# A change to a kernel

A Trainium2 kernel in raw Bass. Each change is traced through the code before it is run; then its result is given, and at the end why.

## The inputs

From the reference program:

~~~python
D_MODEL = 2048
BATCH = 1
SEQ = 256
DEPTH = 1
GRID_W = 64
MIX_WIDTH = D_MODEL
CONV_WIDTH = MIX_WIDTH // 2
NA_HEADS = 16
NA_HEAD_DIM = (MIX_WIDTH - CONV_WIDTH) // NA_HEADS
NA_WIDTH = NA_HEADS * NA_HEAD_DIM
CONV_KERNEL = 31
WIN_ROWS_MAX = 8
WIN_COLS = 16
D_FF = 4 * D_MODEL
IN_COLS = 2 * CONV_WIDTH + 3 * NA_WIDTH
RMS_EPS = 1e-6
LN_EPS = 1e-5
NEG_INF = -1e30
MLA_HEADS = 16
Q_LORA = 512
KV_LORA = 512
QK_NOPE = 128
QK_ROPE = 64
V_HEAD = 128
QK_HEAD = QK_NOPE + QK_ROPE
ROPE_THETA = 10000.0
Q_BLOCK = 128
SGU_WIDTH = D_MODEL
SGU_GROUPS = 8
SGU_GROUP_DIM = SGU_WIDTH // SGU_GROUPS
CHUNK = 128
PEER_HEADS = 8
N_KEYS = 128
N_EXPERTS = N_KEYS * N_KEYS
PEER_TOPK = 16
KEY_DIM = 128
TOKEN_BLOCK = 128
EPS = 1e-6
OFF_CQ = Q_LORA
OFF_CKV = OFF_CQ + KV_LORA
OFF_KPE = OFF_CKV + QK_ROPE
OFF_SGU = OFF_KPE + 2 * SGU_WIDTH
IN_COLS_2 = OFF_SGU + 2 * D_MODEL
_drawn_inputs = setup_inputs
def setup_inputs(seed=0):
    out = dict(first_inputs(seed))
    for name, value in second_inputs(seed + 1).items():
        if name != "x":
            out[name + "_2"] = value
    return out
def setup_inputs(seed=0):
    import zlib
    import numpy as np
    out = dict(_drawn_inputs(seed))
    spreads = {}
    factors = {'b_dw': 3.148,
     'conv_ln_b': 4.581,
     'rpb': 6.706,
     'g_norm1_2': 2.685,
     'g_q_a_2': 8.0,
     'g_kv_a_2': 5.564,
     'sgu_ln_g_2': 5.312,
     'sgu_ln_b_2': 26.381,
     'b_spatial_2': 3.853,
     'b_gate_2': 22.818,
     'g_norm2_2': 8.0}
    for name, (base, spread) in spreads.items():
        noise = np.random.default_rng([zlib.crc32(name.encode()), seed]).standard_normal(out[name].shape)
        drawn = base * np.exp(spread * noise) if base else spread * noise
        out[name] = __import__('jax').numpy.asarray(drawn.astype(out[name].dtype))
    for name, factor in factors.items():
        out[name] = (out[name] * factor).astype(out[name].dtype)
    return out
~~~

## The kernel

This version passes the check below. Parts that the changes do not touch are left out, as marked.

~~~python
from contextlib import ExitStack
import concourse.bass as bass
import numpy as np
from concourse import mybir
F32 = mybir.dt.float32
F32R = mybir.dt.float32r
I32 = mybir.dt.int32
U32 = mybir.dt.uint32
U8 = mybir.dt.uint8
ACT = mybir.ActivationFunctionType
ALU = mybir.AluOpType
AX = mybir.AxisListType
# ... lines 13 to 17 left out
CW = D // 2
CC = CW // P
TAPS = 31
PADT = T + TAPS - 1
HEADS, HD = 16, 64
# ... lines 23 to 27 left out
QK = NOPE + ROPE
# ... lines 29 to 41 left out
VECS = [("pre_mix_g", DC), ("pre_mlp_g", DC), ("g_norm1_2", DC), ("g_norm2_2", DC), ("conv_ln_g", CC),
        ("conv_ln_b", CC), ("b_dw", CC), ("g_q_a_2", LC), ("g_kv_a_2", LC), ("b_spatial_2", GROUPS)]
# ... lines 44 to 63 left out
class Steps:
    def __init__(self, eng, sem, start=0):
        self.eng, self.sem, self.start, self.n = eng, sem, start, 0
    def __call__(self, instruction):
        instruction.then_inc(self.sem, 1)
        self.n += 1
        self.eng.wait_ge(self.sem, self.start + self.n)
    def all(self, *instructions):
        for instruction in instructions:
            instruction.then_inc(self.sem, 1)
        self.n += len(instructions)
        self.eng.wait_ge(self.sem, self.start + self.n)
class Core:
    def __init__(self, nc, ctx):
# ... lines 78 to 88 left out
        self.small = sb("small", [P, 64])
# ... lines 90 to 102 left out
        self.factor = self.small[:, 40:42]
# ... lines 104 to 113 left out
    def v(self, name, chunk=0, n=1):
        return self.vec[:, VEC_AT[name] + chunk:VEC_AT[name] + chunk + n]
# ... lines 116 to 123 left out
    def clear(self, pool, old):
# ... lines 125 to 129 left out
        self.nc.gpsimd.memset(self.small[:, 63:64], 0.0).then_inc(self.old_cleared, 1)
# ... lines 131 to 215 left out
def dense(core, name, n, source, evacuate, nexts, w=512, dve_slab=None, before=None,
          act_tile=None, dve_tile=None, act_slab=None, pool_part=None, after_slab=None, pe_slab=None, block=None, p0=0):
    nc, base, outs = core.nc, core.tiles, core.outs
    split = core.ahead
    core.ahead = 1 if nexts is not None else 0
# ... lines 221 to 324 left out
def rms_factor(nc, dve, step, ms, out, tmp, width, eps, mean_ready, rooted, k):
    nc.vector.tensor_scalar(ms, ms, 1.0 / width, eps, ALU.mult, ALU.add).then_inc(mean_ready, 1)
    dve.wait_ge(rooted, k)
    step(nc.vector.reciprocal(out, tmp))
# ... lines 329 to 332 left out
def newton_root(nc, step, ms, out, tmp):
    step(nc.vector.reciprocal(out, tmp))
# ... lines 335 to 340 left out
def residual_tile_stage(core, block, branch, eps, gain_name, junk, nexts=None, evacuate=None, next_w=512):
    nc, base, outs, x = core.nc, core.tiles, core.outs, core.x
    core.ahead = 1
    ms, rf, tmp, parts, parts_x = (core.small[:, a:b] for a, b in ((0, 2), (2, 4), (4, 6), (16, 24), (24, 32)))
# ... lines 345 to 347 left out
    core.x_added = (x_ready, 2 * 4)
# ... lines 349 to 398 left out
    def _(act):
        def high(q):
            for c in range(4 * q, 4 * q + 4):
                act.wait_ge(x_turned, c + 5)
                nc.scalar.activation(core.th[:, c, :], bank(c), ACT.Copy, scale=gain(c)).then_inc(x_high, 1)
        def high_first(half):
            o = slice(half * P, (half + 1) * P)
            for c in range(4):
                act.wait_ge(x_turned, 4 * half + c + 1)
                nc.scalar.activation(core.th[:, c, o], bank(c)[:, o], ACT.Copy, scale=gain(c)).then_inc(x_high, 1)
# ... lines 409 to 444 left out
    def _(dve):
        step = Steps(dve, steps)
# ... lines 447 to 457 left out
        def add(q, halves=range(NH)):
# ... lines 459 to 504 left out
def mlp_stage(core, block, w_up, w_down, gain_row, gains, total, gained, nexts, scratch, junk, old):
    nc, base, outs = core.nc, core.tiles - 1, core.outs - 1
    parts = core.small[:, 16:24]
# ... lines 508 to 510 left out
    done, core.ahead, LAST = RING + core.ahead, 1, QUARTERS - 1
# ... lines 512 to 515 left out
    with ExitStack() as local:
        core.local = local
# ... lines 518 to 567 left out
        def _(act):
            def read_out(q, n):
                tile = q * (2 * NT) + (base + n)
                act.wait_ge(core.slabs_used, tile * RING + (RING + 2))
                for half in range(NH):
                    nc.scalar.activation(relu[:, n % 2, half, :], core.ps[:, 2 * (n % 2) + half, :],
                                         ACT.Relu, scale=core.factor[:, half:half + 1]).then_inc(core.outs_free, 1)
# ... lines 575 to 601 left out
            nc.scalar.activation(core.small[:, 60:61], core.ident[:, 0:1], ACT.Sqrt)
# ... lines 603 to 614 left out
        def _(dve):
            nc.vector.memset(core.small[:, 62:63], 0.0).then_inc(f_low, 2)
# ... lines 617 to 628 left out
            def scale(n):
# ... lines 630 to 638 left out
            def others(q, done=0, last=False):
                for n in range(1, 2 * NT):
                    for i in range(RING):
# ... lines 642 to 647 left out
                        if last and i == 1 and n > NT:
                            scale(n - 1 - NT)
# ... lines 650 to 674 left out
    def gain(dve, half):
        dve.wait_ge(last_read, half + 1)
        if half:
            nc.vector.memset(core.small[:, 62:63], 0.0).then_inc(core.outs_free, 2)
# ... lines 679 to 686 left out
def load_biases(sp, rpb, bias, biases_in, n):
# ... lines 688 to 690 left out
                  [[1, GRID_W], [(2 * WR - 1) * (2 * WC - 1), HEADS], [1, GRID_W]])
    dst = bias[r * GRID_W:(r + 1) * GRID_W, :, half, k * GRID_W:(k + 1) * GRID_W]
    sp.dma_start(dst, src).then_inc(biases_in[half], 16)
IN_TILES, MIX_TILES, PAIR_TILES = 10, 14, 8
EVEN_BY_ACT = 10
IN_SLABS, MIX_SLABS = IN_TILES * RING, MIX_TILES * RING
TAPS_FROM, TAPS_EACH = 8, 10
def mixing_slab(s):
    if s < IN_SLABS:
        return s // RING, s % RING
    j = s - IN_SLABS
    if j < 8:
        return IN_TILES + j // 2 % 2, 2 * (j // 4) + j % 2
    return IN_TILES + j // RING, j % RING
def last_mixing_slab(t):
    return max(s for s in range(MIX_SLABS) if mixing_slab(s)[0] == t)
def mixing_source(w_in, w_out, s):
    t, r = mixing_slab(s)
    if t < PAIR_TILES:
        at = (0 if t < 4 else 2 * CW) + t % 4 * T
        return tile_view(w_in, at, T)(r), tile_view(w_in, at + CW, T)(r)
    if t < IN_TILES:
        return tile_view(w_in, 4 * CW + (t - 8) * 512)(r)
    return tile_view(w_out, (t - IN_TILES) * 512)(r)
def mixing_stage(core, block, ins, nexts, b):
    nc, base, outs, x = core.nc, core.tiles, core.outs, core.x
    w_in, w_out, rpb, gain_row = (ins[n][0] for n in ("w_in", "w_out", "rpb", "post_mix_g"))
    core.ahead = 1
    const_in, gain_rows_in, rows_in, taps_in, rows_turned, rows_copied, taps_turned, taps_copied = core.new(
        "const_in", "first_rows_in", "rows_in", "taps_in", "rows_turned", "rows_copied", "taps_turned", "taps_copied")
    table_in, = core.new("table_in")
    x_in = core.new(*[f"x_in_{q}" for q in range(4)])
    x_turned, x_high, x_low, x_sums, mean_ready, x_rooted, factored = core.new(
        "x_turned", "x_high", "x_low", "x_sums", "mean_ready", "x_rooted", "factor_steps")
    ms, tmp, x_parts = core.small[:, 0:2], core.small[:, 4:6], core.small[:, 24:32]
    scale, side = HD ** -0.5, (TAPS - 1) // 2
    (upper_biases_in, lower_biases_in, windows_made, gates_ready, pads, ones_in, gated_turned, gated_laid, taps) = core.new(
        "upper_biases_in", "lower_biases_in", "windows_made", "gates_ready", "pads", "ones_in", "gated_turned", "gated_laid",
        "taps_done")
    (mean, centred, squared, var, var_in, rooted, normed, sig, affine, silu, c_high, c_low, stat_steps) = core.new(
        "mean", "centred", "squared", "var", "var_in", "rooted", "normed", "sigmoid", "affine", "silu_ready", "conv_high",
        "conv_low", "stat_steps")
    (qk_turned, qk_laid, scored, masked, exps, inverted, evened, evened_act, probs_turned, probs_laid, mixed, a_high, a_low) = core.new(
        "qk_turned", "qk_laid", "scored", "masks_and_peaks", "exps_ready", "inverted", "probs_even", "probs_even_by_act", "probs_turned",
        "probs_laid", "mixed", "attended_high", "attended_low")
    gains_in, summed, scaled = core.new("gain_rows_in", "squares_summed", "branch_scaled")
    first_half_done, last_squared = core.new("first_half_done", "last_tile_squared")
    first_taps, = core.new("first_taps")
    biases_in = (upper_biases_in, lower_biases_in)
    parts = core.small[:, 16:24]
    work = [(c, k) for c0 in range(0, CC, 2) for k in range(1, TAPS) for c in (c0, c0 + 1)]
    taps_slabs = -(-len(work) // TAPS_EACH)
# ... lines 743 to 748 stand in the diff
        return core.slabs_used, base * RING + last_mixing_slab(t) + 3
    def bank(t, half):
        return core.ps[:, 2 * (t % 2) + half, :]
    def chunks(z, g):
        return z[:, 4 * g:4 * g + 4, :]
    def mix_bank(g):
        return core.ps[:, MIX_BANKS[g], :].rearrange("p (c t) -> p c t", c=2)
    def cols(t):
        return slice((t - IN_TILES) * 512, (t - IN_TILES + 1) * 512)
    def x_bank(c):
        return core.ps[:, 4 + c % 4, 0:T]
    def x_gain(c):
        return core.v("pre_mix_g", c)
    def head_biases(h, half):
        m = b.bias[:, h, half]
        return bass.AP(m.tensor, m.offset + GRID_W - 1, [list(m.ap[0]), [GRID_W, ROWS], [-1, GRID_W]])
    @block.sync
    def _(sp):
        def some_biases(n0, n):
            for k in range(n0, n0 + n):
                load_biases(sp, rpb, b.bias, biases_in, k)
        sp.dma_start(core.const[:], ins["shape_constants"][:, 0:C_KEPT]).then_inc(const_in, 16)
        x_rows = ins["x"][0].rearrange("(h p) d -> p h d", p=P)
        for s in range(RING):
            columns = slice(s * 512, (s + 1) * 512)
            sp.dma_start(x[:, :, columns], x_rows[:, :, columns]).then_inc(x_in[s], 16)
            core.load_slab(sp, lambda i: mixing_source(w_in, w_out, s), 0, s, first=True)
        some_biases(0, ROWS)
        for s in range(RING, MIX_SLABS):
            core.load_slab(sp, lambda i: mixing_source(w_in, w_out, s), base + s // RING, s % RING)
            if s < 2 * RING:
                some_biases(ROWS + 2 * (s - RING), 2)
            elif s < 3 * RING:
                some_biases(2 * ROWS + s - RING, 1)
            if s == IN_SLABS + RING:
                sp.wait_ge(silu, 2)
                sp.dma_start(b.gains[:], gain_row.partition_broadcast(P)).then_inc(gains_in, 16)
        for i in range(RING):
            core.load_slab(sp, nexts, base + MIX_TILES, i)
    @block.gpsimd
    def _(pool):
        nc.gpsimd.memset(b.ut[:, :, 0:side], 0.0).then_inc(pads, 1)
        nc.gpsimd.memset(b.ut[:, :, side + T:], 0.0).then_inc(pads, 1)
        nc.gpsimd.memset(b.ones[:], 1.0 / CW).then_inc(ones_in, 1)
        pool.wait_ge(const_in, 16)
        pool.wait_ge(pads, 2)
        pool.wait_ge(ones_in, 1)
        step = Steps(pool, windows_made)
        for odd in range(2):
            o = slice((1 - odd) * HD, (2 - odd) * HD)
            mine = core.const[o, C_ID + (1 - odd) * GRID_W:C_ID + (2 - odd) * GRID_W]
            reach = core.const[o, C_NA:C_NA + T]
# ... lines 801 to 808 left out
    def _(pe):
# ... lines 810 to 818 left out
        def turn_taps():
# ... lines 820 to 822 left out
            for c in range(CC):
# ... lines 824 to 873 left out
        def weigh_values(g):
# ... lines 875 to 884 left out
            for h in range(4 * g, 4 * g + 4):
                at, c = h % 2 * HD, h // 2 % 2
                for k in range(NH):
                    last = mm(core.ps[at:at + HD, MIX_BANKS[g], c * T:(c + 1) * T], b.v[:, k, h * HD:(h + 1) * HD],
                              b.bias[:, h, k, :], start=k == 0, stop=k == NH - 1)
            last.then_inc(mixed, 1)
        def sum_conv(p):
            pe.wait_ge(ones_in, 1)
            pe.wait_ge(taps, 2 * (TAPS - 1) * (p + 1))
            for c in (2 * p, 2 * p + 1):
                last = mm(core.ps[:, 7, 0:T], b.ones[:], b.conv[:, c, :], start=c == 0, stop=c == CC - 1)
            if p == CC // 2 - 1:
                last.then_inc(mean, 1)
        def sum_squares():
            for c in range(CC):
                pe.wait_ge(squared, c // 4 + 1)
                last = mm(core.ps[:, 7, T:2 * T], b.ones[:], b.sq[:, c, :], start=c == 0, stop=c == CC - 1)
# ... lines 902 to 906 left out
        for s in range(MIX_SLABS):
# ... lines 908 to 915 left out
            if s == RING:
                pe.wait_ge(rows_copied, 2)
# ... lines 918 to 932 left out
            if s in laid_at:
                sum_conv(laid_at.index(s))
            if s == laid_at[-1] + 2:
# ... lines 936 to 939 left out
    def _(act):
        def x_high_part(q):
            act.wait_ge(rows_copied, 1)
            for c in range(4 * q, 4 * q + 4):
                act.wait_ge(x_turned, c + 1)
                nc.scalar.activation(core.th[:, c, :], x_bank(c), ACT.Copy, scale=x_gain(c)).then_inc(x_high, 1)
# ... lines 946 to 961 left out
        nc.scalar.activation(core.small[:, 60:61], b.ones[:, 0:1], ACT.Copy, scale=b.ones[:, 0:1]).then_inc(table_in, 1)
        def read_out(t):
            act.wait_ge(*used(t))
            if t == 0:
                act.wait_ge(factored, 6)
            for half in range(NH):
                f = core.factor[:, half:half + 1]
                if t < 4:
                    if t >= 2:
                        act.wait_ge(gated_turned, t - 1)
                    nc.scalar.activation(b.raw[:, t % 2, half, T:], bank(t, half)[:, T:], ACT.Sigmoid,
                                         scale=f).then_inc(gates_ready, 1)
                elif t < 8:
                    if t < 6:
                        act.wait_ge(gated_turned, t - 1)
                    else:
                        act.wait_ge(qk_turned, 2 * (t - 5))
                    nc.scalar.activation(b.raw[:, t % 2, half, :], bank(t, half), ACT.Copy, scale=f).then_inc(core.outs_free, 1)
                else:
                    nc.scalar.activation(b.v[:, half, (t - 8) * 512:(t - 7) * 512], bank(t, half), ACT.Copy,
                                         scale=f).then_inc(core.outs_free, 1)
        def lay_gated(t):
            act.wait_ge(gated_turned, t + 1)
            nc.scalar.copy(b.ut[:, 2 * t:2 * t + 2, side:side + T],
                           core.ps[:, 4, :].rearrange("p (c t) -> p c t", c=2)).then_inc(gated_laid, 1)
            if t == 0:
                act.wait_ge(pads, 2)
                act.wait_ge(rows_copied, 2)
                act.wait_ge(taps_copied, 1)
            act.wait_ge(gated_laid, t + 1)
            for c in (2 * t, 2 * t + 1):
                nc.scalar.activation(b.conv[:, c, :], b.ut[:, c, 0:T], ACT.Identity, scale=b.wdw_t[:, c, 0:1],
                                     bias=core.v("b_dw", c)).then_inc(first_taps, 1)
        def lay_heads(u):
            act.wait_ge(qk_turned, u + 1)
            if u >= 2:
                act.wait_ge(scored, 2 * (u - 1))
            for odd in range(2):
                o = slice(odd * HD, (odd + 1) * HD)
                nc.scalar.activation(b.qk[o, u % 2, odd, 0], core.ps[o, 4, 0:T], ACT.Copy, scale=scale).then_inc(qk_laid, 1)
                nc.scalar.copy(b.qk[o, u % 2, odd, 1], core.ps[o, 4, T:2 * T]).then_inc(qk_laid, 1)
        def lay_probs(h):
            act.wait_ge(probs_turned, h + 1)
            nc.scalar.copy(b.bias[:, h, :, :], core.ps[:, 6, :].rearrange("p (k t) -> p k t", k=2)).then_inc(probs_laid, 1)
        def exponents(h):
            for half in range(NH):
                act.wait_ge(masked, NH * h + half + 1)
                nc.scalar.activation(b.s[:, h % 2, half, :], b.s[:, h % 2, half, :], ACT.Exp,
                                     bias=b.peak[:, h % 2, half:half + 1], scale=-1.0,
                                     accum_out=b.total[:, h, half:half + 1]).then_inc(exps, 1)
        def even(h):
            act.wait_ge(inverted, h + 1)
            for half in range(NH):
                nc.scalar.activation(b.s[:, h % 2, half, :], b.s[:, h % 2, half, :], ACT.Copy,
                                     scale=b.inverse[:, h, half:half + 1]).then_inc(evened_act, 1)
        def squares_of_conv():
# ... lines 1018 to 1028 stand in the diff
        def attended_high(g):
            act.wait_ge(mixed, g + 1)
            nc.scalar.copy(core.th[:, CC + 2 * g:CC + 2 * g + 2, :], mix_bank(g)).then_inc(a_high, 1)
        def square(t, half):
            if t > IN_TILES or half == 0:
                act.wait_ge(summed, t - IN_TILES)
            n = 4 * half + t - IN_TILES
            return nc.scalar.activation(b.junk[:, half, :], bank(t, half), ACT.Square, accum_out=parts[:, n:n + 1])
        def sums(t):
            act.wait_ge(*used(t))
            if t > IN_TILES:
                act.wait_ge(core.outs_free, (t + outs) * 2 + 4)
            square(t, 1).then_inc(summed, 1)
            act.wait_ge(scaled, t - IN_TILES + 1)
            square(t, 0).then_inc(core.outs_free, 1)
        for s in range(MIX_SLABS):
            core.paired = min(s // RING + 1, PAIR_TILES)
            if s in (0, 2, 3):
                x_high_part(max(s - 1, 0))
            core.split_high(act, base + s // RING, s % RING)
            if s == 2:
                x_squares(0)
            if s == 3:
                x_high_part(3)
                x_squares(1)
            if s == RING:
                x_squares(2)
                x_squares(3)
                act.wait_ge(mean_ready, 1)
                nc.scalar.activation(tmp, ms, ACT.Sqrt).then_inc(x_rooted, 1)
            if 25 <= s < 25 + HEADS:
                lay_probs(s - 25)
            if 24 <= s < 24 + EVEN_BY_ACT:
                even(s - 24)
            if s % RING == 0 and 0 < s <= IN_SLABS:
                read_out(s // RING - 1)
            if s in (7, 11, 15, 19):
                lay_gated(s // RING - 1)
            if 22 <= s < 38 and s % RING in (2, 3):
                lay_heads(2 * (s // RING - 5) + s % RING - 2)
            if s == laid_at[-1] + 2:
                squares_of_conv()
# ... lines 1071 to 1080 stand in the diff
            if s == 41:
                attended_high(0)
            if 41 <= s < 44:
                attended_high(s - 40)
            if s in (47, 49, 53):
                sums({47: 10, 49: 11, 53: 12}[s])
        nc.scalar.activation(core.small[:, 60:61], core.ident[:, 0:1], ACT.Sqrt)
        core.split_high(act, base + MIX_TILES, 0)
    @block.vector
    def _(dve):
        tt = nc.vector.tensor_tensor
        def x_low_part(q):
            for c in range(4 * q, 4 * q + 4):
                dve.wait_ge(x_high, c + 1)
                nc.vector.scalar_tensor_tensor(out=core.tl[:, c, :], in0=x_bank(c), scalar=x_gain(c),
                                               in1=core.th[:, c, :].bitcast(F32), op0=ALU.mult,
                                               op1=ALU.subtract).then_inc(x_low, 1)
# ... lines 1098 to 1103 stand in the diff
        def x_factor():
            step = Steps(dve, factored)
            dve.wait_ge(x_sums, 2 * 4)
            step(nc.vector.tensor_reduce(ms, x_parts.rearrange("p (h q) -> p h q", h=NH), AX.X, ALU.add))
            nc.vector.tensor_scalar(ms, ms, 1.0 / D, 1e-6, ALU.mult, ALU.add).then_inc(mean_ready, 1)
            dve.wait_ge(x_rooted, 1)
            newton_root(nc, step, ms, core.factor, tmp)
        nc.vector.memset(core.small[:, 8:9], 0.0).then_inc(core.slabs_used, 2)
        nc.vector.memset(core.small[:, 9:10], 0.0).then_inc(core.outs_free, 4)
        dve.wait_ge(rows_turned, 1)
        nc.vector.tensor_copy(core.vec[:, 0:DC], core.ps[:, 0, 0:DC]).then_inc(rows_copied, 1)
        def gate(t):
            for half in range(NH):
                dve.wait_ge(gates_ready, 2 * t + half + 1)
                o = b.raw[:, t % 2, half, T:]
                nc.vector.scalar_tensor_tensor(out=o, in0=bank(t, half)[:, 0:T], scalar=core.factor[:, half:half + 1], in1=o,
                                               op0=ALU.mult, op1=ALU.mult).then_inc(core.outs_free, 1)
        def some_taps(n0, n1):
            for n in range(n0, n1):
                c, k = work[n]
                if k == 1:
                    dve.wait_ge(first_taps, c + 1)
                else:
                    dve.wait_ge(taps, n - 1)
                nc.vector.scalar_tensor_tensor(out=b.conv[:, c, :], in0=b.ut[:, c, k:k + T], scalar=b.wdw_t[:, c, k:k + 1],
                                               in1=b.conv[:, c, :], op0=ALU.mult, op1=ALU.add).then_inc(taps, 1)
        def mask_and_peak(h):
            dve.wait_ge(scored, h + 1)
            if h == 0:
                for half in range(NH):
                    dve.wait_ge(biases_in[half], 16 * ROWS * NH)
            if h >= 2:
                dve.wait_ge(probs_turned, h - 1)
            for half in range(NH):
                o = b.s[:, h % 2, half].rearrange("p (r k) -> p r k", k=GRID_W)
                i = core.ps[:, 5, half * T:(half + 1) * T].rearrange("p (r k) -> p r k", k=GRID_W)
                nc.vector.tensor_tensor_reduce(out=o, in0=i, in1=head_biases(h, half), scale=-1.0, scalar=3e38, op0=ALU.add,
                                               op1=ALU.min, accum_out=b.peak[:, h % 2, half:half + 1]).then_inc(masked, 1)
        def even(h):
            dve.wait_ge(exps, 2 * h + 2)
            nc.vector.reciprocal(b.inverse[:, h, :], b.total[:, h, :]).then_inc(inverted, 1)
            if h < EVEN_BY_ACT:
                return
            dve.wait_ge(inverted, h + 1)
            tt(b.s[:, h % 2], b.s[:, h % 2], b.inverse[:, h, :].unsqueeze(2).broadcast_to([P, NH, T]),
               ALU.mult).then_inc(evened, 1)
        def centre():
            dve.wait_ge(mean, 1)
            m = core.ps[:, 7, 0:T].unsqueeze(1).broadcast_to([P, 4, T])
            for g in range(2):
                tt(chunks(b.xc, g), chunks(b.conv, g), m, ALU.subtract).then_inc(centred, 1)
        def variance():
            dve.wait_ge(var, 1)
            nc.vector.tensor_scalar(VAR, core.ps[:, 7, T:2 * T], 1e-5, None, ALU.add).then_inc(var_in, 1)
        def deviation():
            step = Steps(dve, stat_steps)
            dve.wait_ge(rooted, 1)
            step(nc.vector.reciprocal(MEAN, ROOT))
            step(tt(ROOT, MEAN, MEAN, ALU.mult))
            step(tt(ROOT, ROOT, VAR, ALU.mult))
            step(nc.vector.tensor_scalar(ROOT, ROOT, -0.5, 1.5, ALU.mult, ALU.add))
            step(tt(MEAN, MEAN, ROOT, ALU.mult))
        def norm():
            r = MEAN.unsqueeze(1).broadcast_to([P, 4, T])
            for g in range(2):
                tt(chunks(b.xc, g), chunks(b.xc, g), r, ALU.mult).then_inc(normed, 1)
        def scale_conv():
            for c in range(CC):
# ... lines 1172 to 1182 stand in the diff
        def attended_low(g):
            dve.wait_ge(a_high, g + 1)
            c = slice(CC + 2 * g, CC + 2 * g + 2)
            tt(core.tl[:, c, :], mix_bank(g), core.th[:, c, :].bitcast(F32), ALU.subtract).then_inc(a_low, 1)
        def branch_scale(t):
            if t == IN_TILES:
                dve.wait_ge(gains_in, 16)
            dve.wait_ge(*used(t))
            tt(b.mix[:, 0, cols(t)], bank(t, 0), b.gains[:, cols(t)], ALU.mult).then_inc(scaled, 1)
            dve.wait_ge(summed, t - IN_TILES + 1)
            tt(b.mix[:, 1, cols(t)], bank(t, 1), b.gains[:, cols(t)], ALU.mult).then_inc(core.outs_free, 1)
        for s in range(MIX_SLABS):
            if s in (0, 2, 3):
                x_low_part(max(s - 1, 0))
            if s == IN_SLABS:
                conv_low(0)
            core.split_low(dve, base + s // RING, s % RING)
            if s == IN_SLABS:
                conv_low(1)
            if s == 3:
                x_low_part(3)
                copy_taps()
            if s == RING:
                x_factor()
            if s in (5, 9, 13, 17):
                gate(s // RING - 1)
            if s == laid_at[-1] + 4:
                variance()
            if 24 <= s < 24 + HEADS:
                even(s - 24)
            if 23 <= s < 23 + HEADS:
                mask_and_peak(s - 23)
            if TAPS_FROM <= s < TAPS_FROM + taps_slabs:
                some_taps((s - TAPS_FROM) * TAPS_EACH, min((s - TAPS_FROM + 1) * TAPS_EACH, len(work)))
            if s == laid_at[-1] + 2:
                centre()
            if s == laid_at[-1] + 4:
                deviation()
# ... lines 1221 to 1228 stand in the diff
                attended_low(s - 40)
            if s in (47, 49, 53):
                branch_scale({47: 10, 49: 11, 53: 12}[s])
        core.split_low(dve, base + MIX_TILES, 0)
    LAST_TILE = MIX_TILES - 1
    def last_square(act, half):
        if half == 0:
            act.wait_ge(first_half_done, 1)
            act.wait_ge(*evacuated(LAST_TILE - 1))
        else:
            act.wait_ge(*used(LAST_TILE))
        n = 4 * half + LAST_TILE - IN_TILES
        nc.scalar.activation(b.junk[:, half, :], bank(LAST_TILE, half), ACT.Square,
                             accum_out=parts[:, n:n + 1]).then_inc(last_squared, 1)
    def gain_half(half):
        return nc.vector.tensor_tensor(b.mix[:, half, cols(LAST_TILE)], bank(LAST_TILE, half), b.gains[:, cols(LAST_TILE)],
                                       ALU.mult)
    def gain(dve, half):
        gain_half(half).then_inc(core.outs_free, 1)
    branch = Branch()
    branch.square, branch.gain = last_square, gain
    branch.read_first = branch.read_second = lambda dve: None
    branch.squared, branch.gained, branch.mean_early = last_squared, b.mix, True
    branch.gained_before = evacuated(LAST_TILE - 1)
    core.tiles += MIX_TILES
    core.outs += MIX_TILES
    branch.gained_last = core.outs_free, core.outs * 2 + 4
    return branch
def rotate(nc, step, x1, x2, cos, sin, t1, t2):
    tt = nc.vector.tensor_tensor
    step(tt(t1, x1, sin, ALU.mult))
    step(tt(t2, x2, sin, ALU.mult))
    step(tt(x1, x1, cos, ALU.mult))
    step(tt(x2, x2, cos, ALU.mult))
    step(tt(x1, x1, t2, ALU.subtract))
    step(tt(x2, x2, t1, ALU.add))
def latent_hooks(core, lat, ch, cl, kr, cos, sin, positions, junk, few):
    nc = core.nc
    two_pi = 6.283185307179586
    c1 = 6.28125
    c2 = float(np.float32(two_pi - c1))
    c2 = float(np.float32(int(c2 * 2 ** 22) / 2 ** 22))
    c3 = float(np.float32(two_pi - c1 - c2))
    magic = 12582912.0
    outs = core.outs
    (pos_in, sums, mean_ready, rooted, done, scaled, turned, high, low, angles, tables, kr_ready, kr_turned,
     kr_read) = core.new(
        "pos_in", "sums_ready", "mean_ready", "rooted", "dve_done", "normed", "turned", "high", "low",
        "angles", "tables", "kr_ready", "kr_turned", "kr_read")
    squares, = core.scratch(junk, ("junk", [P, 4, LORA]))
    pos_i, pos, ang, turns, r_sin, r_cos, t1, t2 = core.scratch(
        few, ("pos_i", [P, NH], I32), ("pos", [P, NH]), ("ang", [P, NH, 32]), ("turns", [P, NH, 32]),
        ("r_sin", [P, NH, 32]), ("r_cos", [P, NH, 32]), ("t1", [P, NH, 32]), ("t2", [P, NH, 32]))
    ms, rf, tmp = core.small[:, 0:4], core.small[:, 4:8], core.small[:, 8:12]
# ... lines 1283 to 1290 left out
    def by_scalar(act, slab):
# ... lines 1292 to 1298 left out
        if 7 <= slab < 11:
            for c in (2 * slab - 14, 2 * slab - 13):
                act.wait_ge(turned, c + 1)
                nc.scalar.activation(ch[:, c, :], bank(c), ACT.Copy, scale=core.v("g_q_a_2", c)).then_inc(high, 1)
# ... lines 1303 to 1309 left out
    def by_vector(dve, slab, step=[]):
        if not step:
            step.append(Steps(dve, done))
        step = step[0]
# ... lines 1314 to 1345 left out
        if slab == 12:
# ... lines 1347 to 1349 left out
            nc.vector.memset(core.small[:, 62:63], 0.0).then_inc(kr_ready, 1)
# ... lines 1351 to 1379 left out
def latent_dense(core, block, source, ch, cl, q, kv, nexts, mix, cos, sin, t1_at, t2_at):
    nc, base, outs = core.nc, core.tiles, core.outs
    split, core.ahead = core.ahead, 1
# ... lines 1383 to 1418 left out
    def _(dve):
        step = Steps(dve, rotating)
        def rotate_heads(n):
# ... lines 1422 to 1425 left out
            nc.vector.memset(core.small[:, 62:63], 0.0).then_inc(rotated, 1)
# ... lines 1427 to 1439 left out
def sgu_hooks(core, u, v, w, g_rows, b_rows, w_in, g_in, b_in, scratch):
    nc = core.nc
    outs = core.outs
    (turned, w_ready, sums, sums_dve, centred, mean_ready, rooted, done, scaled, normed, mixed, read) = core.new(
        "turned", "w_ready", "sums_by_act", "sums_by_dve", "centred", "mean_ready", "rooted", "dve_done",
        "scaled", "normed", "mixed", "read")
    wt, junk = core.scratch(scratch, ("w_spatial_t", [P, GROUPS, P]), ("junk", [P, D]))
    mean, ms, rf, tmp = (core.small[:, k:k + 2] for k in (12, 14, 16, 18))
# ... lines 1448 to 1450 left out
    def by_tensor(pe, slab):
# ... lines 1452 to 1456 left out
        if slab in (6, 7, 10, 11):
            first = {6: 0, 7: 2, 10: 4, 11: 6}[slab]
            for g in (first, first + 1):
                pe.wait_ge(normed, g + 1)
# ... lines 1461 to 1487 left out
    def by_vector(dve, slab, step=[]):
        if not step:
            step.append(Steps(dve, done))
        step = step[0]
# ... lines 1492 to 1511 left out
        if 5 <= slab < 9:
# ... lines 1513 to 1517 left out
            for g in (2 * slab - 10, 2 * slab - 9):
                dve.wait_ge(scaled, 2 * g + 2)
                o = v[:, :, columns(g)]
                nc.vector.tensor_tensor(o, o, b_rows[:, columns(g)].unsqueeze(1).broadcast_to([P, NH, GD]),
                                        ALU.add).then_inc(normed, 1)
# ... lines 1523 to 1527 left out
def gates_and_heads_stage(core, block, source, b_gate, q, kv, kr, rotated, masks, ob, nexts, scratch, few, z_th, z_tl):
    nc, base, outs = core.nc, core.tiles, core.outs
    split, core.ahead = core.ahead, 1
# ... lines 1531 to 1533 left out
    scale = QK ** -0.5
    width = 3 * P
    spans = ((0, P), (P, T))
    with ExitStack() as local:
        core.local = local
        (b_in0, b_in1, opened, scaled, merged, stepped, qk_copied, qr_copied, masked, peaked, exps, probs_copied,
         inverted, normed, masks_made, z_turned, z_high, z_low) = core.new(
            "b_piece_in0", "b_piece_in1", "gates_open", "scaled", "merged", "heads_stepped", "qk_copied", "qr_copied", "masked",
            "peaks_ready", "probs_ready", "probs_copied", "inverted", "normed", "masks_made", "z_turned", "z_high", "z_low")
# ... lines 1543 to 1548 left out
        after = Named()
        after.z_low = z_low
# ... lines 1551 to 1569 left out
        def open_gates_of(act, t):
            act.wait_ge(core.outs_free, (t + outs) * 2 + 6)
            nc.scalar.activation(g[:], g[:], ACT.Sigmoid).then_inc(opened, 1)
# ... lines 1573 to 1583 left out
        def merge_of(dve, t):
# ... lines 1585 to 1589 left out
            else:
                dve.wait_ge(normed, 2 * HEADS)
# ... lines 1592 to 1597 left out
        after.read_out_last = lambda dve: read_out_of(dve, n - 1)
        after.merge_last = lambda dve: merge_of(dve, n - 1)
        after.turn, after.high, after.low = turn_merged, high_merged, low_merged
# ... lines 1601 to 1623 left out
        def _(pe):
            mm = nc.tensor.matmul
            def weigh_values(h):
                pe.wait_ge(probs_copied, h + 1)
                pe.wait_ge(normed, 2 * h)
# ... lines 1629 to 1678 left out
        def _(act):
            def step(k):
                act.wait_ge(stepped, k + 1)
                if k < HEADS:
                    nc.scalar.copy(qk_t[:], core.ps[:, 4, :]).then_inc(qk_copied, 1)
                h = k - 2
                if 0 <= h < HEADS:
                    nc.scalar.copy(pt[:], core.ps[:, 6, 0:width]).then_inc(probs_copied, 1)
                h = k - 1
                if 0 <= h < HEADS:
                    act.wait_ge(peaked, h + 1)
                    for half, (at, m) in enumerate(spans):
                        nc.scalar.activation(s[:, at:at + m], s[:, at:at + m], ACT.Exp, bias=peak[:, half:half + 1],
                                             accum_out=total[:, h, half:half + 1]).then_inc(exps, 1)
                h = k - 3
                if 0 <= h < HEADS:
                    act.wait_ge(inverted, h + 1)
                    act.wait_ge(qr_copied, min(k + 1, HEADS))
                    for half in range(NH):
                        nc.scalar.activation(key(h, half), core.ps[:, 7, half * VH:(half + 1) * VH], ACT.Copy,
                                             scale=inverse[:, h, half:half + 1]).then_inc(normed, 1)
# ... lines 1700 to 1710 left out
        after.open_last = lambda act: open_gates_of(act, n - 1)
# ... lines 1712 to 1718 left out
        def _(dve):
            def step(k):
                dve.wait_ge(stepped, k + 1)
                if k < HEADS:
                    nc.vector.tensor_copy(qr_t[:], core.ps[:, 7, T:T + P]).then_inc(qr_copied, 1)
                h = k - 1
                if 0 <= h < HEADS:
                    dve.wait_ge(exps, 2 * h)
                    dve.wait_ge(masks_made, 3)
                    for half, (at, m) in enumerate(spans):
                        nc.vector.scalar_tensor_tensor(out=s[:, at:at + m], in0=score_bank(half), scalar=scale,
                                                       in1=masks[:, at:at + m], op0=ALU.mult, op1=ALU.add).then_inc(masked, 1)
                    for half, (at, m) in enumerate(spans):
                        dve.wait_ge(masked, NH * h + half + 1)
                        last = nc.vector.tensor_reduce(peak[:, half:half + 1], s[:, at:at + m], AX.X, ALU.max, negate=True)
                    last.then_inc(peaked, 1)
                h = k - 2
                if 0 <= h < HEADS:
                    dve.wait_ge(exps, 2 * h + 2)
                    nc.vector.reciprocal(inverse[:, h, :], total[:, h, :]).then_inc(inverted, 1)
# ... lines 1739 to 1782 left out
    step.all(v.scalar_tensor_tensor(out=b.expert_f[:], in0=b.keys_of[:, 0, where], scalar=float(NKEYS),
                                    in1=b.keys_of[:, 1, where], op0=ALU.mult, op1=ALU.add))
# ... lines 1785 to 1798 left out
def out_and_queries_stage(core, block, w_out, w_queries, gain_rows, keys_in_dram, x_home, peer_u, p, z, z_th, z_tl):
    nc, base, outs = core.nc, core.tiles, core.outs
    split, core.ahead = core.ahead, 0
    x, W = core.x, 512
    ms, tmp, parts = core.small[:, 0:2], core.small[:, 4:6], core.small[:, 16:24]
# ... lines 1804 to 1807 left out
    with ExitStack() as local:
        core.local = local
# ... lines 1810 to 1899 left out
        def _(act):
            def high(q):
                for c in range(4 * q, 4 * q + 4):
                    act.wait_ge(x_turned, c + 1)
                    nc.scalar.activation(p.th[:, c, :], bank(c), ACT.Copy, scale=gain(c)).then_inc(x_high, 1)
# ... lines 1905 to 1924 left out
            def copy_scores(t):
                act.wait_ge(factored, 6)
                for half in range(NH):
                    act.wait_ge(scored, 2 * t + half + 1)
                    nc.scalar.activation(p.sub[:, half, 4 * t:4 * t + 4, :],
                                         core.ps[:, 4 + half, :].rearrange("p (j n) -> p j n", j=4), ACT.Copy,
                                         scale=core.factor[:, half:half + 1]).then_inc(scores_out, 1)
# ... lines 1932 to 1967 left out
        def _(dve):
            step, pick_step = Steps(dve, factored), Steps(dve, steps)
# ... lines 1970 to 2018 left out
def peer_stage(core, block, p, peer_u, peer_v, counts, gain, out):
# ... lines 2020 to 2027 left out
    with ExitStack() as local:
        core.local = local
        (done, freed, shifted, exped, gelued, weighted, turned, columns, rows_hot, rows_one, hot_used, distant, read,
         iota_in, sums_in, x_back, gain_in, sums, mean_ready, rooted, normed, stored, final, piece_used,
         pieces_indexed, slab_used, quarters_turned, quarters_laid, rows_dotted) = core.new(
            "dve_done", "rows_used", "shifted", "exponentiated", "gelued", "weighted", "picks_turned",
            "columns_copied", "rows_hot", "rows_one", "hot_used", "distant", "spread_read", "iota_in",
            "sums_in", "x_back", "gain_in", "x_sums", "mean_ready", "rooted", "normed",
# ... lines 2036 to 2067 left out
        ms, rf, tmp, sums_of = core.small[:, 0:2], core.small[:, 2:4], core.small[:, 4:6], core.small[:, 16:24]
# ... lines 2069 to 2086 left out
        def _(sp):
# ... lines 2088 to 2100 left out
            for half in range(NH):
                for at, count in ((slice(PIECE, D), 3), (slice(0, PIECE), 4)):
                    sp.wait_ge(normed, 4 * half + count)
# ... lines 2104 to 2122 left out
        def _(dve):
            step, final_step = Steps(dve, done), Steps(dve, final)
# ... lines 2125 to 2130 left out
            def share(half):
                dve.wait_ge(exped, half + 1)
                step(nc.vector.tensor_reduce(p.total[:], tops(half), AX.X, ALU.add))
                step(nc.vector.reciprocal(p.total[:], p.total[:]))
# ... lines 2135 to 2152 left out
            nc.vector.memset(core.small[:, 60:61], 0.0).then_inc(freed, GR)
            nc.vector.memset(core.small[:, 61:62], 0.0).then_inc(hot_used, 8)
            nc.vector.memset(core.small[:, 62:63], 0.0).then_inc(read, 2)
            dve.wait_ge(p.scores_out, 2 * 4)
            parts_left = 3 * (UNITS - EARLY_UNITS)
            def dot(n):
# ... lines 2159 to 2162 left out
                nc.vector.tensor_tensor_reduce(out=junk[:, k % 2, :], in0=rows[:, n % GR, :], in1=p.h2[:, n // PICKS, :],
                                               scale=1.0, scalar=0.0, op0=ALU.mult, op1=ALU.add,
                                               accum_out=weight[:, n:n + 1]).then_inc(freed, 1)
            def diagonal(n):
# ... lines 2167 to 2169 left out
                nc.vector.tensor_tensor_reduce(out=junk[:, k % 2, 0:P], in0=core.ps[:, (7, 5)[i % 2], 0:P],
                                               in1=core.ident, scale=1.0, scalar=0.0, op0=ALU.mult, op1=ALU.add,
# ... lines 2172 to 2223 left out
            for half in range(NH):
# ... lines 2225 to 2230 left out
                for side, at, n in [(core.ps[:, 3 * half + q, 0:n], PIECE + at, n) for q, (at, n) in enumerate(PARTS)] + [
                        (summed[:, half, :], 0, PIECE)]:
                    nc.vector.scalar_tensor_tensor(out=result[:, half, at:at + n], in0=side, scalar=rf[:, mine],
                                                   in1=gains[:, at:at + n], op0=ALU.mult, op1=ALU.mult).then_inc(normed, 1)
# ... lines 2235 to 2314 left out
        def _(act):
            def hot_by_scalar(count, t, at):
                act.wait_ge(hot_used, t + (at + 4))
                for w in range(2):
                    for i in range(4):
                        n = at + i
                        nc.scalar.activation((row_hot, col_hot)[w][:, n % 8, :], iota, ACT.Abs, scale=-1.0,
                                             bias=turned_keys[:, w, bass.ds(t + n, 1)]).then_inc(distant, 1)
                act.wait_ge(distant, count)
                for w in range(2):
                    hot = (row_hot, col_hot)[w][:, at % 8:at % 8 + 4, :]
                    nc.scalar.activation(hot, hot, ACT.Relu, scale=-1.0, bias=1.0).then_inc(
                        (rows_one, cols_hot[at % 8 // 4])[w], 4)
                act.wait_ge(rows_one, t + (at + 4))
                for i in range(4):
                    n = at + i
                    nc.scalar.activation(row_hot[:, n % 8, :], row_hot[:, n % 8, :], ACT.Copy,
                                         scale=turned_w[:, bass.ds(t + n, 1)]).then_inc(rows_hot, 1)
# ... lines 2333 to 2336 left out
            def measure_distances():
                for at in range(P):
                    t = token_of(at)
                    for w in range(2):
                        nc.scalar.activation(apart(t, 1, w), iota, ACT.Abs, scale=-1.0,
                                             bias=turned_keys[:, w, t:t + 1]).then_inc(distances_made, 1)
            def hot_columns(at):
# ... lines 2344 to 2346 left out
                nc.scalar.activation(col_hot[:, at % 8:at % 8 + 4, :], apart(token_of(at), 4, 1), ACT.Relu, scale=-1.0,
                                     bias=1.0).then_inc(cols_hot[at % 8 // 4], 4)
# ... lines 2349 to 2355 left out
            def exponentiate(half):
                act.wait_ge(shifted, half + 1)
                mine = p.top[:, half * PH:(half + 1) * PH, :]
                nc.scalar.activation(mine, mine, ACT.Exp).then_inc(exped, 1)
# ... lines 2360 to 2399 left out
            nc.scalar.activation(core.small[:, 60:61], turned_keys[:, 0, 0:1], ACT.Gelu_apprx_tanh).then_inc(distant, 1)
# ... lines 2401 to 2416 left out
            nc.scalar.activation(core.small[:, 60:61], core.ident[:, 0:1], ACT.Sqrt).then_inc(distant, 1)
# ... lines 2418 to 2429 left out
def build(nc, ins, out):
    with ExitStack() as ctx:
        core = Core(nc, ctx)
# ... lines 2433 to 2439 left out
        m.raw_sq = place("sigmoids", [P, CC, T], at=0)
        m.conv = place("conv", [P, CC, T], at=8192)
        m.ut = place("gated_turned", [P, CC, PADT], at=16384)
        m.xc = place("centred", [P, CC, T], at=16384)
        m.wdw_t = place("w_dw_turned", [P, CC, 32], at=25536)
# ... lines 2445 to 2452 left out
        m.sq = place("squares", [P, CC, T], at=51200)
        m.bias = place("biases", [P, HEADS, NH, T], at=61728)
# ... lines 2455 to 2460 left out
        def scale_to(dst, func=ACT.Copy):
            def evacuate(act, t, half, psum):
                return nc.scalar.activation(dst[:, half, bass.ds(t * 512, psum.shape[-1])], psum, func,
                                            scale=core.factor[:, half:half + 1])
# ... lines 2465 to 2480 left out
        def read_key_and_first_u(act, t, half, psum):
            f = core.factor[:, half:half + 1]
            nc.scalar.activation(lat[:, half, KPE:], psum[:, 0:ROPE], ACT.Copy, scale=f)
            return nc.scalar.activation(z_u[:, half, 0:U_FIRST], psum[:, ROPE:KPE_W], ACT.Gelu_apprx_tanh, scale=f)
# ... lines 2485 to 2510 left out
        dense(core, "z_u", 4, lambda t: tile_view(w_in2, t * U_TILE + (Z0 + U_FIRST), U_TILE),
              lambda act, t, half, psum: nc.scalar.activation(
                  z_u[:, half, U_FIRST + t * U_TILE:U_FIRST + (t + 1) * U_TILE], psum, ACT.Gelu_apprx_tanh,
                  scale=core.factor[:, half:half + 1]),
# ... lines 2515 to 2525 left out
        after = gates_and_heads_stage(core, block, gate_source, ins["b_gate_2"][0], q, kv, kr, rotated, causal3[:], z_u,
                                      tile_view(w_out2, 0), 73 * KB, 92 * KB, z_th, z_tl)
# ... lines 2528 to 2552 left out
_INS = ["x", "w_in", "w_dw", "b_dw", "conv_ln_g", "conv_ln_b", "rpb", "w_out", "w_up", "w_down", "pre_mix_g",
# ... lines 2554 to 2578 left out
~~~

## The check

Each version is built for the chip and then run in the instruction-level simulator with its race detector on. The run must end, and the outputs must be finite and agree with the reference within bounds. A version can fail by a data race, a semaphore race, a deadlock, NaN or inf, wrong values, a read of memory that it has not written, or a refusal by the build. The simulator fills memory that was never written with NaN and refuses most reads of bytes that still belong to an earlier tile.

## Change 1, to the kernel above

~~~diff
--- before.py
+++ after.py
@@ -743,6 +743,8 @@
     laid_at = [TAPS_FROM + (2 * (TAPS - 1) * (p + 1) - 1) // TAPS_EACH for p in range(CC // 2)]
     MEAN, VAR, ROOT = b.stat[:, 0, :], b.stat[:, 1, :], b.stat[:, 2, :]
     MIX_BANKS = (5, 4, 6, 7)
+    minus_both = core.small[:, 44:44 + 2 * CC]
+    minus_gain, minus_shift = minus_both[:, 0:CC], minus_both[:, CC:]
     def evacuated(t):
         return core.outs_free, (t + outs) * 2 + 6
     def used(t):
@@ -1018,11 +1020,12 @@
             for g in range(2):
                 act.wait_ge(centred, g + 1)
                 nc.scalar.activation(chunks(b.sq, g), chunks(b.xc, g), ACT.Square).then_inc(squared, 1)
-        def sigmoids():
-            for c in range(CC):
-                act.wait_ge(normed, c // 4 + 1)
-                nc.scalar.activation(b.raw_sq[:, c, :], b.xc[:, c, :], ACT.Sigmoid, scale=core.v("conv_ln_g", c),
-                                     bias=core.v("conv_ln_b", c)).then_inc(sig, 1)
+        def decays(g):
+            act.wait_ge(rows_copied, 3)
+            act.wait_ge(normed, g + 1)
+            for c in range(4 * g, 4 * g + 4):
+                nc.scalar.activation(b.raw_sq[:, c, :], b.xc[:, c, :], ACT.Exp, scale=minus_gain[:, c:c + 1],
+                                     bias=minus_shift[:, c:c + 1]).then_inc(sig, 1)
         def conv_high(g):
             act.wait_ge(silu, g + 1)
             nc.scalar.copy(chunks(core.th, g), chunks(b.conv, g)).then_inc(c_high, 1)
@@ -1071,10 +1074,10 @@
             if s == laid_at[-1] + 4:
                 act.wait_ge(var_in, 1)
                 nc.scalar.activation(ROOT, VAR, ACT.Sqrt).then_inc(rooted, 1)
-            if s == laid_at[-1] + 6:
-                sigmoids()
             if 23 <= s < 23 + HEADS:
                 exponents(s - 23)
+            if s in (laid_at[-1] + 6, laid_at[-1] + 7):
+                decays(s - laid_at[-1] - 6)
             if s == 39:
                 conv_high(0)
                 conv_high(1)
@@ -1098,6 +1101,8 @@
         def copy_taps():
             dve.wait_ge(rows_turned, 2)
             nc.vector.tensor_copy(core.vec[:, DC:VEC_ROWS], core.ps[:, 3, DC:VEC_ROWS]).then_inc(rows_copied, 1)
+            dve.wait_ge(rows_copied, 2)
+            nc.vector.tensor_scalar(minus_both, core.v("conv_ln_g", 0, 2 * CC), -1.0, None, ALU.mult).then_inc(rows_copied, 1)
             dve.wait_ge(taps_turned, 1)
             nc.vector.tensor_copy(b.wdw_t[:, :, 0:TAPS],
                                   core.ps[:, 2, 0:CC * 32].rearrange("p (c k) -> p c k", k=32)[:, :, 0:TAPS]).then_inc(taps_copied, 1)
@@ -1172,11 +1177,14 @@
                 dve.wait_ge(normed, c // 4 + 1)
                 nc.vector.tensor_scalar(b.conv[:, c, :], b.xc[:, c, :], core.v("conv_ln_g", c), core.v("conv_ln_b", c),
                                         ALU.mult, ALU.add).then_inc(affine, 1)
-        def swish():
-            for g in range(2):
-                dve.wait_ge(sig, 4 * g + 4)
-                dve.wait_ge(affine, 4 * g + 4)
-                tt(chunks(b.conv, g), chunks(b.conv, g), chunks(b.raw_sq, g), ALU.mult).then_inc(silu, 1)
+        def swish(g):
+            step = Steps(dve, stat_steps, 6 + 2 * g)
+            e = chunks(b.raw_sq, g)
+            dve.wait_ge(sig, 4 * g + 4)
+            step(nc.vector.tensor_scalar(e, e, 1.0, None, ALU.add))
+            step(nc.vector.reciprocal(e, e))
+            dve.wait_ge(affine, 4 * g + 4)
+            tt(chunks(b.conv, g), chunks(b.conv, g), e, ALU.mult).then_inc(silu, 1)
         def conv_low(g):
             dve.wait_ge(c_high, g + 1)
             tt(chunks(core.tl, g), chunks(b.conv, g), chunks(core.th, g).bitcast(F32), ALU.subtract).then_inc(c_low, 1)
@@ -1221,8 +1229,8 @@
             if s == laid_at[-1] + 5:
                 norm()
                 scale_conv()
-            if s == 39:
-                swish()
+            if s in (38, 39):
+                swish(s - 38)
             if s == 41:
                 attended_low(0)
             if 41 <= s < 44:
~~~

### Trace

1. The diff, hunk by hunk.
 - Names: `minus_both = core.small[:, 44:44 + 2 * CC]`, split into `minus_gain` and `minus_shift`.
 - Scalar engine: `sigmoids()` becomes `decays(g)`, with `ACT.Exp`, scale and bias read from those columns, and new wait `rows_copied >= 3`. It touches `b.raw_sq`, `b.xc`, `sig`.
 - Scalar loop: `sigmoids()` at `laid_at[-1] + 6` goes; `decays(0)` and `decays(1)` run at +6 and +7, after `exponents`.
 - Vector engine, `copy_taps`: a wait on `rows_copied >= 2` and a `tensor_scalar` into `minus_both` that increments `rows_copied`.
 - Vector engine, `swish(g)`: `Steps(dve, stat_steps, 6 + 2 * g)`, an add of 1.0, a reciprocal, then the product.
 - Vector loop: `swish(s - 38)` at slabs 38 and 39 instead of `swish()` at 39.

2. Columns. `CC` follows from `VECS` and `P`: with D = 2048, CW = 1024 and CC = 8, so `minus_both` is columns 44 to 59. Do the printed users of `small` overlap it? `core.factor` is 40:42, the warm-up activations use 60:61, memsets use 62 and 63, and other views end at column 32. In this stage `x_parts` is 24:32 and `parts` 16:24. The printed uses miss 44:60. Core's left-out lines 90 to 102 may name other columns.

3. Order of the vector names. Is `core.v("conv_ln_g", 0, 2 * CC)` gain followed by shift? `VECS` puts `("conv_ln_g", CC), ("conv_ln_b", CC)` side by side, so 16 columns are eight gains then eight shifts. They lie after `pre_mix_g`'s DC columns, in the part `copy_taps` writes from `core.ps[:, 3, DC:VEC_ROWS]`. `dve.wait_ge(rows_copied, 2)` follows that copy; the first copy of `core.vec[:, 0:DC]` gave 1 and this gives 2. The read is guarded by a completion semaphore, which the Trainium skill's VectorE page names as one of the cures for a stale read after a write on the same engine.

4. `rows_copied`. Old waits are for 1 and 2. The third increment comes from the same engine, after the engine has already waited for 2, so a wait for 1 or 2 cannot be met by the third standing in for an earlier one. `decays` waits for 3 before it reads `minus_gain`, so the writer is ordered before the reader.

5. Slab numbers. `work` has 8 * 30 = 240 entries, `TAPS_EACH` 10. For p = 0, 1, 2, 3 the terms (60(p+1) - 1) // 10 are 5, 11, 17, 23, so `laid_at` is 13, 19, 25, 31. Thus `squares_of_conv` and `centre` are at 33, `variance` and `deviation` at 35, `norm` and `scale_conv` at 36, `decays` at 37 and 38, `swish` at 38 and 39.

6. `decays`. For g = 0 it waits `normed >= 1` and covers c = 0..3; for g = 1, `normed >= 2` and c = 4..7. `sig` reaches 4, then 8, matching `4 * g + 4`. The affine value of exp is exp(-(gain * x + shift)), and 1 / (1 + e) is the sigmoid. An Exp overflow would need an argument beyond about 88; a normalised value with a shift scaled by 4.581 gives no sign of that. Operands are SBUF [P, 1] pointers, legal for an activation. Does the new place make a cross wait? `exponents(15)` at 38 waits `masked >= 32`; the vector queue issues `mask_and_peak(15)` at 38 before `swish(0)`, so that wait does not depend on `swish`.

7. `swish` and `stat_steps`. `Steps.__call__` does `instruction.then_inc(self.sem, 1)`, `self.n += 1`, then `self.eng.wait_ge(self.sem, self.start + self.n)`. The start must equal the value already in the semaphore. What has `deviation` left there? Its calls, printed without a gap, are:
 - `step(nc.vector.reciprocal(MEAN, ROOT))`: 1
 - `step(tt(ROOT, MEAN, MEAN, ALU.mult))`: 2
 - `step(tt(ROOT, ROOT, VAR, ALU.mult))`: 3
 - `step(nc.vector.tensor_scalar(ROOT, ROOT, -0.5, 1.5, ...))`: 4
 - `step(tt(MEAN, MEAN, ROOT, ALU.mult))`: 5
 So it stands at 5, not 6.

8. Does anything supply a sixth? `norm` increments `normed`, `scale_conv` `affine`, `variance` `var_in`, `centre` `centred`. `x_factor` makes its `Steps` on `factored`, and the 6 awaited in `act.wait_ge(factored, 6)` is one reduce plus the root's steps on that other semaphore. On the scalar side `rooted`, `squared` and `sig` are used. No printed line outside `deviation` and `swish` names `stat_steps` after its creation. The left-out lines of the tensor engine's body and of the scalar engine's `x_squares` cannot be read, but nothing printed points to an increment there.

9. Slab 38 by hand. `dve.wait_ge(sig, 4)` is met by `decays(0)` of slab 37. The add `e + 1` executes and takes `stat_steps` from 5 to 6. Then `dve.wait_ge(stat_steps, 6 + 0 + 1)` asks for 7. The next increment is attached to `reciprocal(e, e)`, which sits behind this wait on the same in-order vector queue. No other engine has a printed increment to give, so the wait stands for ever.

10. Consequences. `silu` stays at 0. `conv_high(0)` on the scalar engine at slab 39 waits `silu >= 1` and stops; sync at `s == IN_SLABS + RING` = 44 waits `silu >= 2` and stops. `split_low` on the vector queue for later slabs is never issued, so the tensor engine runs dry too. Nothing re-enters to free the vector engine.

11. The remaining hunk. For g = 1 the start would be 8; two steps from 6 for g = 0 would end at 8, so the two starts agree with each other and only the base is off by one. In-place `tensor_scalar` and `reciprocal` on `e` use identical addresses, and each is ordered by its step.

12. Weighing. The columns, the order of gain and shift, `rows_copied` and the exponent arithmetic close. The base of 6 against five counted steps does not depend on schedule: the vector engine should stall at slab 38 on its first `swish` step, before any output is produced. The forecast is a hang, with the only reservation being an unseen increment of `stat_steps`.

Verdict before the run: it deadlocks (chance of passing: 4 in 100).

### Result

The version deadlocked.

~~~text
DeadlockException: Deadlock detected!
simulate(): machine quiescent with 8 timeline(s) still parked — deadlock:
  Core 0: DVE waits for an instruction of its own.
  The program has branches, so an instruction said to be still to come may never run.
  Core 0: DVE is stuck at I-3618 (Reciprocal, kernel.py:1185): stat_steps_6 (Sem150) is 6 and must be >= 7. DVE I-3618 (Reciprocal, kernel.py:1185) would add 1, but DVE is stuck at it; 2 more instructions would add to it.
  Core 0: PL is stuck at I-7884 (UnconditionalBranch, just before kernel.py:606): mixed_7 (Sem161) is 0 and must be >= 4. PE I-1683 (Matmult, kernel.py:890) would add 1, but comes 13 instructions after I-1668, where PE is stuck; 3 more instructions would add to it.
  Core 0: ACT is stuck at I-2662 (TensorCopy, kernel.py:1031): silu_ready_6 (Sem147) is 0 and must be >= 1. DVE I-3621 (TensorTensor, kernel.py:1187) would add 1, but comes 2 instructions after I-3618, where DVE is stuck; 1 more instruction would add to it.
  Core 0: PE is stuck at I-1668 (EventSemaphore, just before kernel.py:873): probs_even_7 (Sem157) is 5 and must be >= 6. DVE I-3629 (TensorTensor, kernel.py:1153) would add 1, but comes 6 instructions after I-3618, where DVE is stuck.
  Core 0: SP is stuck at I-219 (DMACopy, kernel.py:154): low_ready (Sem105) is 78 and must be >= 80. DVE I-3623 (TensorTensor, kernel.py:169) would add 1, but comes 3 instructions after I-3618, where DVE is stuck; 473 more instructions would add to it.
~~~

## Trying a fix

Steps 7 to 9 found this fault: `deviation` leaves `stat_steps` at 5, and the base of `6 + 2 * g` counts one more. The message agrees: DVE stands at `Reciprocal` with `stat_steps_6` at 6 after the add, and needs 7. The base has to be 5, which serves both groups.

~~~diff
--- before.py
+++ after.py
@@ -1179,5 +1179,5 @@
                                         ALU.mult, ALU.add).then_inc(affine, 1)
         def swish(g):
-            step = Steps(dve, stat_steps, 6 + 2 * g)
+            step = Steps(dve, stat_steps, 5 + 2 * g)
             e = chunks(b.raw_sq, g)
             dve.wait_ge(sig, 4 * g + 4)
~~~

With base 5 the waits of `swish(0)` are for 6 and 7 and those of `swish(1)` for 8 and 9, each supplied by the instruction in front of it, so the queue moves on. The hang may have hidden a second fault: an overlap of columns 44 to 59 of `small` in a left-out line, an overflow of `ACT.Exp`, or a count around the moved `decays`. The printed lines show none of these. Chance of passing: 85 in 100.

The patched version passed the check.

The pass confirms that base 5 lets both `swish` calls run through, and that columns 44 to 59, the `ACT.Exp` and the moved `decays` gave no fault on this run's inputs. It does not prove these for other inputs, and the patched version was not run on a chip. The patch cures the fault: it adds no extra order, gives up no part of the change, and no other printed place needs mending.

## Why change 1 failed

The deciding rule comes from the code: a `Steps` start must equal the value that its semaphore holds when the first step is issued. Before the change `deviation` was the one printed user of `stat_steps`, with a start of 0, and `swish` waited for `sig` and `affine` alone, so no start had to match an earlier count.

A chip would hang too, by reading (not run): the wait can never be met, and the Trainium skill's page on debugging hangs lists unsatisfiable semaphore waits as a cause of hangs.

The trace in hindsight. The cause was right. Steps 7 and 9 decided it.

Step 10 is false in two clauses. "sync at `s == IN_SLABS + RING` = 44 waits `silu >= 2` and stops": SP is stuck earlier, at a `DMACopy`, I-219, on `low_ready`, 78 against 80. "so the tensor engine runs dry too": PE is stuck on `probs_even`, 5 against 6, for want of `even(15)`, which the vector engine would issue at slab 39. The step's ACT wait, `silu >= 1`, matches the message.

The reservation about an unseen `stat_steps` increment is settled: the value was 6 after the add. Step 2 left columns 44 to 59 open to left-out lines; the patched version shows no conflict in that run. Its list of printed uses is incomplete: memsets in `peer_stage` also write columns 60 and 61, so "other views end at column 32" is false for 61. Neither is in 44 to 59, so its conclusion about the printed uses stands. Step 2 also says that `CC` follows from `VECS` and `P`: the code has `CC = CW // P`, and `VECS` only uses it. The value 8 is right.

To carry over. When a second `Steps` is built on a semaphore that an earlier one used, count all the earlier increments of that semaphore, from `step` calls or otherwise, and compare the total with the new start.
